# A change to a kernel

A Trainium2 kernel in raw Bass. Each change is traced through the code before it is run; then its result is given, and at the end why.

## The inputs

From the reference program:

~~~python
D_MODEL = 1024
BATCH = 1
SEQ = 256
DEPTH = 2
CHUNK = 64
N_MIXERS = 3
ALPHA = (2.0 * DEPTH) ** 0.25
BETA = (8.0 * DEPTH) ** -0.25
LN_EPS = 1e-5
RMS_EPS = 1e-6
SC_WIDTH = 3
MLA_HEADS = 8
QK_NOPE = 128
QK_ROPE = 64
V_HEAD = 128
Q_LORA = 3 * D_MODEL // 8
KV_LORA = D_MODEL // 4
ROPE_THETA = 10000.0
Q_BLOCK = 128
CONF_WIDTH = 31
D_FF = 4 * D_MODEL
N_A = len(range(0, DEPTH, N_MIXERS))
N_B = len(range(1, DEPTH, N_MIXERS))
N_C = len(range(2, DEPTH, N_MIXERS))
DEPTH_2 = 1
LEFT_CHUNKS = 8
BAND = LEFT_CHUNKS + 1
EPS = 1e-5
D_FF_2 = 2816
SSD_HEADS = 16
SSD_HEAD_DIM = 64
SSD_INNER = SSD_HEADS * SSD_HEAD_DIM
SSD_GROUPS = 2
SSD_STATE = 128
CONV_WIDTH = 4
CONV_DIM = SSD_INNER + 2 * SSD_GROUPS * SSD_STATE
ATT_HEADS = 8
ATT_HEAD_DIM = 64
ATT_INNER = ATT_HEADS * ATT_HEAD_DIM
MAX_REL = 256
MIX_WIDTH = SSD_INNER + ATT_INNER
PROJ_DIM = SSD_INNER + CONV_DIM + SSD_HEADS + 3 * ATT_INNER
_drawn_inputs = setup_inputs
def setup_inputs(seed=0):
    out = dict(first_inputs(seed))
    for name, value in second_inputs(seed + 1).items():
        if name != "x":
            out[name + "_2"] = value
    return out
def setup_inputs(seed=0):
    import zlib
    import numpy as np
    out = dict(_drawn_inputs(seed))
    spreads = {}
    factors = {'mla_g_q': 8.0,
     'mla_g_kv': 8.0,
     'ffn1_norm_2': 5.394,
     'mix_norm_2': 2.936,
     'conv_b_2': 15.315,
     'ssd_norm_2': 27.529,
     'rel_bias_2': 26.563,
     'ffn2_norm_2': 23.028,
     'final_norm_2': 22.773,
     'd_skip_2': 46.108}
    for name, (base, spread) in spreads.items():
        noise = np.random.default_rng([zlib.crc32(name.encode()), seed]).standard_normal(out[name].shape)
        drawn = base * np.exp(spread * noise) if base else spread * noise
        out[name] = __import__('jax').numpy.asarray(drawn.astype(out[name].dtype))
    for name, factor in factors.items():
        out[name] = (out[name] * factor).astype(out[name].dtype)
    return out
~~~

## The kernel

This version passes the check below. Parts that the changes do not touch are left out, as marked.

~~~python
from contextlib import ExitStack
import numpy as np
import concourse.bass as bass
from concourse import mybir
F32 = mybir.dt.float32
F32R = mybir.dt.float32r
BF16 = mybir.dt.bfloat16
ACT = mybir.ActivationFunctionType
ALU = mybir.AluOpType
AX_X = mybir.AxisListType.X
P = 128
TOKENS = 256
TILES = TOKENS // P
D = 1024
KD = D // P
HALF = 512
CHUNK_F = 256
CT = CHUNK_F // P
RING = 4
# ... lines 20 to 26 left out
D_FF = 4096
D_FF_2 = 2816
HEADS = 8
NOPE, ROPE, Q_LORA, KV_LORA = 128, 64, 384, 256
# ... lines 31 to 47 left out
ROWS = ROW_XBC_B + XT
C_ID, C_TRI, C_AFTER, C_SWAP, C_COS, C_SIN = 0, 128, 256, 384, 512, 768
C_ALL = 1024
def shape_constants():
# ... lines 52 to 57 left out
    for d in range(P):
        src, sign = (d + h, -1.0) if d % ROPE < h else (d - h, 1.0)
# ... lines 60 to 65 left out
def two_blocks(nc, t, consts, out):
    FF_CHUNKS = D_FF // CHUNK_F
    SG_CHUNKS = D_FF_2 // CHUNK_F
    SC_CHUNKS = D // CHUNK_F
    N_SC = 4 * SC_CHUNKS
    N_FF = 2 * FF_CHUNKS
    N_MLA = 4 + 4 + 2 + 4
    N_SG = 3 * SG_CHUNKS
    MLP_PASSES, GLU_PASSES = (FF_CHUNKS - 4) // 2, (SG_CHUNKS - 3) // 4
    N_HY = 2 + 1 + 6 + 4 + 4 + 6
    S_SC = 0
    DOWN = [S_SC + n for n in (9, 13, 14, 15)]
    S_FF = [S_SC + N_SC, S_SC + N_SC + N_FF + N_MLA]
    S_MLA = S_FF[0] + N_FF
    S_SG = [S_FF[1] + N_FF, S_FF[1] + N_FF + N_SG + N_HY]
    S_HY = S_SG[0] + N_SG
# ... lines 82 to 86 left out
    DQ, KV, UQ, UK, UV, WO = S_MLA, S_MLA + 2, S_MLA + 4, S_MLA + 8, S_MLA + 9, S_MLA + 10
# ... lines 88 to 95 left out
    HV, HX, HQK, HZ, HWO = S_HY, S_HY + 3, S_HY + 9, S_HY + 13, S_HY + 17
# ... lines 97 to 104 left out
    with ExitStack() as ctx:
# ... lines 106 to 112 left out
        x_tok = sb("x_tok", [P, TILES, D])
        normed = sb("normed", [P, TILES, D])
        x_parts = sb("x_parts", [P, KD, 2, TOKENS], F32R)
        xh, xl = x_parts[:, :, 0, :], x_parts[:, :, 1, :]
        hh = sb("hh", [P, 2 * CT, TOKENS], F32R)
        hl = sb("hl", [P, 2 * CT, TOKENS], F32R)
        tmp_a = sb("tmp_a", [P, HALF])
        tmp_b = sb("tmp_b", [P, HALF])
        tmp_c = sb("tmp_c", [P, HALF])
        tmp_d = sb("tmp_d", [P, HALF])
        gain = sb("gain", [P, D])
        bias = sb("bias", [P, D])
        gain2 = sb("gain2", [P, D])
        cst = sb("cst", [P, C_ALL])
        rows = sb("rows", [ROWS, P])
        cols = sb("cols", [P, ROWS])
        zeros = sb("zeros", [P, HALF], BF16)
# ... lines 130 to 139 left out
        acc = ctx.enter_context(nc.psum_tensor("acc", [P, 4, HALF], F32))
        up_banks = ctx.enter_context(nc.psum_tensor("up", [P, 4, HALF], F32))
        up = [up_banks[:, i, :] for i in range(4)]
        ident = cst[:, C_ID:C_ID + P]
        tri = cst[:, C_TRI:C_TRI + P]
        after = cst[:, C_AFTER:C_AFTER + P]
# ... lines 146 to 148 left out
        at = [0]
# ... lines 150 to 166 left out
        at[0] = 0
# ... lines 168 to 183 left out
        y_tok = normed
        z_gate = (bias, xdt_end)
        def adt_tile(tile):
# ... lines 187 to 192 stand in the diff
        first_landed, first_hi, first_lo = sem("first_landed"), sem("first_hi"), sem("first_lo")
        x_landed = [sem(f"x_landed{i}") for i in range(TILES)]
        landed = [sem(f"landed{i}") for i in range(RING)]
        hi_done, lo_done, slab_used = sem("hi_done"), sem("lo_done"), sem("slab_used")
        act_step, dve_step, pool_step = sem("act_step"), sem("dve_step"), sem("pool_step")
        cols_turned, cols_ready, pool_ready = sem("cols_turned"), sem("cols_ready"), sem("pool_ready")
        class Sems:
            def __init__(self, part, names):
                self.s = {n: sem(f"{part}_{n}") for n in names.split()}
            def __getitem__(self, n):
                return self.s[n]
        NORMS = 8
        norm = [Sems(f"norm{b}", "rows rstd tok" + " stat" * (b <= 4) + " resid squares" * (b >= 4)) if b else None for b in range(NORMS)]
        turned, operand_high, operand_low, acc_part, seeded = (
            sem("turned"), sem("operand_high"), sem("operand_low"), sem("acc_part"), sem("seeded"))
# ... lines 208 to 213 left out
        hy = Sems("hy", "rows tap0 conv xbc dt_abs dt_exp adt qk_out v_out cum_ps cum_out cum_rows cum_kept cum_wide0 cum_wide1 decays "
                        "xs_ps xs_out y_skip xdt hank bias_ready cb_ps cb_act cb seg exp seg_w y_ps off_ps off_taken "
                        "y_sum z_gate y_gated sumsq rstd y_n y_ps_t y_hi y_lo gate")
# ... lines 217 to 232 left out
        def pair(a):
            return a.rearrange("p (f n) -> p f n", f=CT)
# ... lines 235 to 248 left out
        def _(sp):
# ... lines 250 to 274 left out
            def mlp_weights(i):
                w1, w2 = up_chunks(t["ff_w1"][i]), down_chunks(t["ff_w2"][i])
                first = up_view(t["ff_w1"][i])
# ... lines 278 to 283 left out
                with sp.Fori(0, MLP_PASSES) as it:
                    for j in range(4):
                        sp.wait_ge(lo_done, 4 * it + (s + 3 + j - RING + 1))
                        chunk = 2 * it + (0, 3, 1, 4)[j]
# ... lines 288 to 382 left out
        def _(pool):
# ... lines 384 to 482 left out
        def _(act):
# ... lines 484 to 488 left out
            def copy(dst, src, **kw):
                return nc.scalar.activation(dst, src, ACT.Copy, **kw)
            def round_slab(m):
                if m >= N_SLABS:
                    return
                act.wait_ge(landed[m % RING], landed_at[m])
                if m >= RING:
                    act.wait_ge(slab_used, m - RING + 1)
                copy(weight_hi[:, m % RING, 0:width[m]], raw[:, m % RING, 0:width[m]]).then_inc(hi_done, 1)
            def round_slab_at(m, off):
# ... lines 499 to 515 stand in the diff
                copy(acc[:, n, :], x_tok[:, tile, h * HALF:(h + 1) * HALF], scale=factor).then_inc(seeded, 1)
# ... lines 517 to 524 stand in the diff
                    else:
                        act.wait_ge(slab_used, last + 1)
# ... lines 527 to 537 stand in the diff
                    nc.scalar.activation(normed[:, tile, c], x_tok[:, tile, c], ACT.Square, scale=float(D) ** -0.5,
                                         accum_out=mean_sq[:, tile, h:h + 1]).then_inc(norm[b]["squares"], 1)
            operand_hi(0)
            act.wait_ge(first_landed, 16)
            copy(columns(weight_hi, 0), columns(raw, 0)).then_inc(first_hi, 1)
            act.wait_ge(landed[0], landed_at[0])
            copy(columns(weight_hi, 1), columns(raw, 1)).then_inc(hi_done, 1)
# ... lines 545 to 583 left out
            def first_chunks(n, s, k, func, src_ready, factor):
# ... lines 585 to 595 left out
                for tile in range(TILES):
                    act.wait_ge(fresh["turned"], TILES * n + tile + 1)
# ... lines 598 to 601 left out
                round_slab(s + 5)
            def mlp_part(i, b):
# ... lines 604 to 611 stand in the diff
                round_slab(s + 6)
                with act.Fori(0, MLP_PASSES) as it:
                    for j in range(4):
                        n = s + 3 + j
                        par = j // 2
# ... lines 617 to 623 stand in the diff
                            small_out(1 - par)
                            round_slab_at(n + RING, 4 * it)
# ... lines 626 to 648 stand in the diff
                round_slab(s + 6)
                act.wait_ge(q["summed"], 2 * before + 1)
                gate()
                def chunk(off, c, j, rounded):
                    n = s + 3 + j
                    act.wait_ge(slab_used, off + (n + 1))
# ... lines 655 to 661 stand in the diff
                    act.wait_ge(slab_used, off + (n + 3))
# ... lines 663 to 666 left out
                def c_par(j):
                    return j // 3 % 2
                with act.Fori(0, GLU_PASSES) as it:
                    for j in range(0, 12, 3):
                        rounded = lambda m: round_slab_at(m, 12 * it)
                        chunk(12 * it, 4 * it + j // 3, j, rounded)
                        next_gate(12 * it, 4 * it + j // 3, j, rounded)
                n = s + N_SG - 6
                act.wait_ge(slab_used, n + 1)
# ... lines 676 to 682 stand in the diff
                act.wait_ge(q["summed"], 2 * (before + SG_CHUNKS - 1) - 1)
# ... lines 684 to 697 stand in the diff
                                     acc[:, 2 * tile, 0:Q_LORA], ACT.Square, scale=float(Q_LORA) ** -0.5,
                                     accum_out=sumsq[:, tile:tile + 1]).then_inc(mla["sumsq"], 1)
            round_slab(DQ + RING)
# ... lines 701 to 736 left out
            def attention(i, scale, maxima, prob, s_tile, t_bank, o_hi, o_tiles, lag):
# ... lines 738 to 756 left out
                def output(h):
                    if h >= lag:
                        g = h - lag
                        act.wait_ge(q["o_ps"], g + 1)
                        dst, src = o_tiles(g)
# ... lines 762 to 764 left out
            for h in range(HEADS + 3):
                output_a(h)
                heads_a(h)
                if h == 1:
                    act.wait_ge(slab_used, UV + 1)
                    copy(v_a[:, 0, :].rearrange("p (h n) -> p h n", h=2), acc[:, 0:2, :]).then_inc(mla["v0"], 1)
                if 2 <= h <= 5:
                    act.wait_ge(mla["v0"], 1)
                    act.wait_ge(mla["v1"], 1)
                    seed(h - 2, (norm[2]["tok"], 2 * TILES), ALPHA)
                if h in (6, 7):
# ... lines 776 to 788 stand in the diff
            round_slab(HV + RING)
            round_slab(HV + 1 + RING)
            act.wait_ge(hy["dt_abs"], 1)
            nc.scalar.activation(dt_work[:, 2, :], dt_work[:, 1, :], ACT.Exp).then_inc(hy["dt_exp"], 1)
            act.wait_ge(hy["rows"], 64)
# ... lines 794 to 815 left out
            def keys_queries(j):
                act.wait_ge(slab_used, HQK + j + 1)
                part = slice(CT * (j % 2), CT * (j % 2) + CT)
                src = up[2 + j % 2][:, :].rearrange("p (f n) -> p f n", f=CT)
# ... lines 820 to 873 left out
            round_slab(HZ + 3 + RING)
            round_slab(HWO + RING)
            for g in range(4):
# ... lines 877 to 888 stand in the diff
            vec = nc.vector
# ... lines 890 to 893 left out
            def rest(dst, whole, high):
                return vec.tensor_tensor(dst, whole, high.bitcast(F32), ALU.subtract)
            def split_slab(m):
                if m >= N_SLABS:
                    return
                dve.wait_ge(hi_done, m + 1)
                w = width[m]
                rest(weight_lo[:, m % RING, 0:w], raw[:, m % RING, 0:w], weight_hi[:, m % RING, 0:w])\
                    .then_inc(lo_done, 1)
# ... lines 903 to 907 left out
            def halves(a):
                return a.rearrange("p (h n) -> p h n", h=2)
            def operand_lo(b, tiles=range(TILES)):
                for tile in tiles:
                    for h in range(2):
                        g = 2 * tile + h
                        dve.wait_ge(operand_high, 4 * b + g + 1)
                        rest(xl[:, 4 * h:4 * h + 4, tile * P:(tile + 1) * P],
                             up[g][:, :].rearrange("p (k n) -> p k n", k=4),
                             xh[:, 4 * h:4 * h + 4, tile * P:(tile + 1) * P]).then_inc(operand_low, 1)
            def product_done(b, tile, h, last):
                if tile == 0:
                    dve.wait_ge(acc_part, 2 * (b - 1) + 1)
                elif h == 0:
                    dve.wait_ge(acc_part, 2 * (b - 1) + 2)
# ... lines 923 to 939 stand in the diff
                        ins = vec.scalar_tensor_tensor(x[:, c], acc[:, 2 * tile + h, :], mean_var[:, tile, 0:1], gain[:, c],
                                                       ALU.subtract, ALU.mult)
                    then(ins)
                    dve.wait_ge(norm[b]["rstd"], roots[tile])
# ... lines 944 to 949 stand in the diff
                    x = x_tok[:, tile, HALVES[h]]
                    product_done(b, tile, h, last)
                    vec.scalar_tensor_tensor(x, acc[:, n, :], factor, x, ALU.mult, ALU.add)\
                        .then_inc(norm[b]["resid"], 1)
            def rms_norm(b, row, roots, rows_landed, tiles=range(TILES), of_acc=False):
# ... lines 955 to 962 stand in the diff
                                                 row[:, c], ALU.mult, ALU.mult).then_inc(norm[b]["tok"], 1)
            operand_lo(0)
            dve.wait_ge(first_hi, 1)
            rest(columns(weight_lo, 0), columns(raw, 0), columns(weight_hi, 0)).then_inc(first_lo, 1)
            dve.wait_ge(hi_done, 1)
            rest(columns(weight_lo, 1), columns(raw, 1), columns(weight_hi, 1)).then_inc(lo_done, 1)
# ... lines 969 to 1002 left out
            layer_norm(1, S_SC + N_SC - 1, 32, "tok")
# ... lines 1004 to 1009 stand in the diff
                    dve.wait_ge(fresh["act"], TILES * n + tile + 1)
                    a = (tmp_a, tmp_b)[tile][:, 0:k * P]
                    b = acc[:, tile, k * P:2 * k * P] if both else a
                    vec.tensor_tensor((tmp_c, tmp_d)[tile][:, 0:k * P], a, b, ALU.mult).then_inc(fresh["hidden"], 1)
# ... lines 1014 to 1019 left out
            def mlp_part(i):
                s, q, before = S_FF[i], mlp, i * (FF_CHUNKS - 2)
                def squared(c, par):
                    vec.tensor_tensor(pair(tmp_b[:, :]), main_part(2 * par), pair(tmp_a[:, :]), ALU.add)\
                        .then_inc(q["summed"], 1)
                    dve.wait_ge(q["summed"], c)
                    vec.scalar_tensor_tensor(tmp_c[:, :], tmp_b[:, :], 0.0, tmp_b[:, :], ALU.max, ALU.mult)\
                        .then_inc(q["squared"], 1)
                first_chunks(i, s, 4, False, q["chunk"])
                dve.wait_ge(q["small_out"], before + 1)
                squared(before + 1, 0)
                split_slab(s + 6)
                with dve.Fori(0, MLP_PASSES) as it:
                    for j in range(4):
                        n = s + 3 + j
                        par = j // 2
                        if j % 2 == 0:
                            dve.wait_ge(q["hidden_hi"], 2 * it + (before + 1 + par))
                            hidden_lo(par, tmp_c).then_inc(q["chunk"], 1)
                        else:
                            dve.wait_ge(q["small_out"], 2 * it + (before + 2 + par))
                            squared(2 * it + (before + 2 + par), 1 - par)
                        split_slab_at(n + RING, 4 * it)
                n = s + N_FF - 5
                dve.wait_ge(q["hidden_hi"], before + FF_CHUNKS - 3)
                hidden_lo(0, tmp_c).then_inc(q["chunk"], 1)
# ... lines 1046 to 1055 stand in the diff
                    dve.wait_ge(q["small_out"], n)
                    vec.tensor_tensor(pair(t[:, :]), main_part(b), pair(t[:, :]), ALU.add).then_inc(q["summed"], 1)
                def gated(c):
                    dve.wait_ge(q["gate"], c)
                    dve.wait_ge(q["summed"], 2 * c)
                    vec.tensor_tensor(tmp_d[:, :], tmp_b[:, :], tmp_c[:, :], ALU.mult).then_inc(q["hidden"], 1)
# ... lines 1062 to 1064 left out
                def chunk(c, j, split):
                    n = s + 3 + j
                    par = (j // 3 + 1) % 2
# ... lines 1068 to 1082 left out
                n, c = s + N_SG - 6, before + SG_CHUNKS - 2
                chunk(SG_CHUNKS - 3, 12 * GLU_PASSES, split_slab)
                summed(2 * c + 1, 0, tmp_a)
# ... lines 1086 to 1097 stand in the diff
            dve.wait_ge(mla["rows"], 32)
            dve.wait_ge(mla["rstd"], 1)
# ... lines 1100 to 1146 left out
            def attention(i, prob, s_bank, row_max, o_part, o_lo, o_hi, lag, late=False):
                q = att[i]
                def step(h, between=None):
# ... lines 1150 to 1161 left out
                    for g in range(max(h - lag - (late and h == HEADS), 0), h - lag + (not late or h != HEADS - 1)):
                        dve.wait_ge(q["o_hi"], g + 1)
                        dst, src = o_part(g)
# ... lines 1165 to 1168 left out
            for h in range(HEADS + 3):
                heads_a(h)
                if h == 1:
                    dve.wait_ge(slab_used, UV + 1)
                    vec.tensor_copy(halves(v_a[:, 1, :]), acc[:, 2:4, :]).then_inc(mla["v1"], 1)
                if h in (7, 8):
                    split_slab((UK, UV)[h - 7] + RING)
            split_slab(WO + RING)
            split_slab(WO + 1 + RING)
# ... lines 1178 to 1190 stand in the diff
            for tile in range(TILES):
                vec.tensor_copy(v_b[:, tile, VDT // 2:], acc[:, 2 * tile + 1, 0:ATT_INNER - VDT // 2])\
# ... lines 1193 to 1195 left out
            x_dt, neg_abs, e_dt, z_dt, z2_dt, series, dt, _, adt, exp_a = [dt_work[:, i, :] for i in range(10)]
            minus_adt = z_dt
            dve.wait_ge(hy["rows"], 64)
# ... lines 1199 to 1316 left out
            split_slab(HWO + RING)
            for g in range(4):
                tile, f = g % 2, g // 2
# ... lines 1320 to 1332 stand in the diff
        def _(pe):
            mm = nc.tensor.matmul
            def weights(m, off=0):
                pe.wait_ge(lo_done, off + (m + 1))
# ... lines 1337 to 1387 left out
            def token_block(dst, s_h, s_l, w_h, w_l, first, last):
                open_group = dict(skip_group_check=True)
                for d, h, l in zip(dst, w_h, w_l):
                    mm(d, s_h, h, start=first, stop=False, **open_group)
                    mm(d, s_h, l, start=False, stop=False, **open_group)
                for d, h in zip(dst, w_h):
                    ins = mm(d, s_l, h, start=False, stop=last, **open_group)
                return ins
# ... lines 1396 to 1402 stand in the diff
                for j in range(k_tiles):
                    if j and between:
                        between()
# ... lines 1406 to 1428 stand in the diff
                for h in range(2):
                    if b:
                        pe.wait_ge(norm[b]["tok"], 2 * tile + h + 1)
                    for j in range(4):
                        f = (4 * h + j) * P
                        ins = nc.tensor.transpose(up[2 * tile + h][:, j * P:(j + 1) * P], src[:, tile, f:f + P], ident)
                    ins.then_inc(turned, 1)
# ... lines 1436 to 1442 left out
            for c in range(SC_CHUNKS):
# ... lines 1444 to 1463 left out
                if c >= 2:
                    weights(m)
                    pe.wait_ge(sc["chunk"], c - 1)
                    pe.wait_ge(seeded, 4)
# ... lines 1468 to 1474 stand in the diff
                def pieces(j, f):
                    at = (f - k_tiles[j][0]) * n * len(dst)
                    return [(d, slice(at + i * n, at + (i + 1) * n)) for i, d in enumerate(dst)]
                for j, ks in enumerate(k_tiles):
                    weights(m + j)
                    for f in ks:
                        if f % 4 == 0:
                            pe.wait_ge(operand_high, 4 * b + 2 * tile + f // 4 + 1)
# ... lines 1483 to 1493 left out
                    if tile:
                        ins.then_inc(slab_used, 1)
# ... lines 1496 to 1502 stand in the diff
                def turn_hidden():
                    for tile in range(TILES):
                        pe.wait_ge(fresh["hidden"], TILES * n + tile + 1)
# ... lines 1506 to 1508 left out
                        ins.then_inc(fresh["turned"], 1)
                weights(s + 2)
                wide_product(s + 2, 0, turn_hidden)
# ... lines 1512 to 1518 stand in the diff
                    for j in range(4):
                        m = s + 3 + j
                        weights(m, 4 * it)
                        if j % 2:
                            wide_product(m, (2, 0)[j // 2])
                        else:
                            pe.wait_ge(q["chunk"], 2 * it + (before + 1 + j // 2))
                            down_product(m, *hidden(j // 2), CT)
                m = s + N_FF - 5
                weights(m)
                pe.wait_ge(q["chunk"], before + FF_CHUNKS - 3)
# ... lines 1530 to 1541 stand in the diff
                    weights(m, off)
                    pe.wait_ge(q["chunk"], c + (before + 2))
                    wide_product(m, 2)
                    weights(m + 1, off)
                    down_product(m + 1, *hidden(par), CT)
                def next_gate(off, c, m):
                    weights(m + 2, off)
                    pe.wait_ge(q["summed"], 2 * c + (sums + 1))
                    wide_product(m + 2, 0)
                with pe.Fori(0, GLU_PASSES) as it:
                    for j in range(4):
                        up_and_down(12 * it, 4 * it + j, s + 3 + 3 * j, j % 2)
                        next_gate(12 * it, 4 * it + j, s + 3 + 3 * j)
                m, c = s + N_SG - 6, SG_CHUNKS - 3
                weights(m)
                pe.wait_ge(q["chunk"], c + (before + 2))
                wide_product(m, 2)
                weights(m + 1)
                pe.wait_ge(q["summed"], 2 * c + (sums + 1))
                wide_product(m + 1, 0)
# ... lines 1562 to 1573 stand in the diff
                        c = k * step
                        cut = slice(tile * P, (tile + 1) * P)
                        ins = token_block([dst(tile)], xh[:, x_tile + k, cut], xl[:, x_tile + k, cut],
# ... lines 1577 to 1598 left out
            for g in range(3):
                pe.wait_ge(mla["latent"], TILES if g < 2 else 2 * TILES)
                blocks = (((0, 0), (0, 1), (1, 0), (1, 1)), ((2, 0), (2, 1)), ((0, 0), (0, 1), (1, 0), (1, 1)))[g]
                src = latent_kv if g == 2 else latent_q
# ... lines 1603 to 1659 left out
            def mla_score(h, tile, dst):
                queries, keys = slice(tile * P, (tile + 1) * P), slice(0, (tile + 1) * P)
                mm(dst, q_nope[:, h, queries], k_nope[:, h, keys], start=True, stop=False, skip_group_check=True)
                mm(dst, q_rot[:, h // 2, queries], k_rot[:, h % 2, keys], start=False, stop=False, skip_group_check=True)
# ... lines 1664 to 1670 stand in the diff
            pe.wait_ge(mla["rotated"], 6)
# ... lines 1672 to 1677 left out
            for k in range(KKV):
                for tile in range(TILES):
                    cut = slice(tile * P, (tile + 1) * P)
# ... lines 1681 to 1695 left out
            for g in range(HEADS + 1):
                if g == 1:
                    step(g, values_ready)
                elif g in (6, 8):
# ... lines 1700 to 1709 stand in the diff
            fresh_product(5, HV, VDT_K, [acc[:, n, 0:VDT // 2] for n in (2, 3)], VDT // 2, 1)
            for j in range(6):
                weights(HX + j)
# ... lines 1713 to 1799 left out
            def first_tile():
                pe.wait_ge(hy["z_gate"], 4 * TILES)
                pe.wait_ge(hy["y_sum"], 2 + 4)
                weights(HWO)
# ... lines 1804 to 1810 stand in the diff
                for n in range(2 * TILES):
# ... lines 1812 to 1819 left out
            weights(HWO + 1)
# ... lines 1821 to 1830 stand in the diff
    "mla_w_uk", "mla_w_uv", "mla_w_o", "ff_w1", "ff_w2", "ln_mix_g", "ln_mix_b", "ln_ff_g", "ln_ff_b",
# ... lines 1832 to 1847 left out
~~~

## The check

Each version is built for the chip and then run in the instruction-level simulator with its race detector on. The run must end, and the outputs must be finite and agree with the reference within bounds. A version can fail by a data race, a semaphore race, a deadlock, NaN or inf, wrong values, a read of memory that it has not written, or a refusal by the build. The simulator fills memory that was never written with NaN and refuses most reads of bytes that still belong to an earlier tile. The race detector takes semaphore waits and drains, with what follows from them, as order. Queue order serves between TensorE's matmuls and transposes, except in the row-tile case below; on another engine it does not order a compute instruction's write after an earlier compute instruction's read, whatever the distance. It also counts as data races, when nothing orders them, two engines on one PSUM bank and 32-partition quadrant, reads included; two matmuls from different row tiles of one tiling mode into one bank and quadrant; and two Pool instructions in which different Q7 cores both read or both write the same 16 partitions, the cores being counted from each operand's start partition. A wait on an engine's compute instruction covers its earlier compute instructions. Most reads of SBUF or PSUM bytes last written under another tensor's name are refused, padding included.

## Change 1, to the kernel above

~~~diff
--- before.py
+++ after.py
@@ -187,6 +187,7 @@
             return dt_work[:, 8, tile * SSD_HEADS:(tile + 1) * SSD_HEADS]
         def cum_head(tile, h):
             return dt_work[:, 4, tile * SSD_HEADS + h:tile * SSD_HEADS + h + 1]
+        end_hi, end_lo = xh[:, 0:2 * CT, P:TOKENS], xl[:, 0:2 * CT, P:TOKENS]
         head_max = sb("head_max", [P, 2, HEADS, 2])
         head_sum = sb("head_sum", [P, 2, HEADS, 2])
         ident_landed, const_landed, out_landed = sem("ident_landed"), sem("const_landed"), sem("out_landed")
@@ -499,17 +500,13 @@
                 act.wait_ge(landed[m % RING], off * (16 // RING) + landed_at[m])
                 act.wait_ge(slab_used, off + (m - RING + 1))
                 copy(weight_hi[:, m % RING, 0:width[m]], raw[:, m % RING, 0:width[m]]).then_inc(hi_done, 1)
-            def operand_hi(b, between=(), first=None):
-                for g in range(4):
-                    tile, h = g // 2, g % 2
-                    act.wait_ge(turned, 4 * b + g + 1)
-                    copy(xh[:, 4 * h:4 * h + 4, tile * P:(tile + 1) * P],
-                         up[g][:, :].rearrange("p (k n) -> p k n", k=4)).then_inc(operand_high, 1)
-                    if g == 1 and first:
-                        first()
-                    if g == 1:
-                        for m in between:
-                            round_slab(m)
+            def operand_hi(b, tiles=range(TILES)):
+                for tile in tiles:
+                    for h in range(2):
+                        g = 2 * tile + h
+                        act.wait_ge(turned, 4 * b + g + 1)
+                        copy(xh[:, 4 * h:4 * h + 4, tile * P:(tile + 1) * P],
+                             up[g][:, :].rearrange("p (k n) -> p k n", k=4)).then_inc(operand_high, 1)
             def seed(n, src_ready, factor):
                 tile, h = n // 2, n % 2
                 act.wait_ge(*src_ready)
@@ -517,8 +514,8 @@
             def keep_residual(n):
                 c = slice((n % 2) * HALF, (n % 2 + 1) * HALF)
                 copy(x_tok[:, n // 2, c], acc[:, n, :], scale=0.5).then_inc(norm[5]["resid"], 1)
-            def acc_squares(b, last, keep):
-                for n in range(2 * TILES):
+            def acc_squares(b, last, parts):
+                for n in parts:
                     tile, h = n // 2, n % 2
                     if n < 3:
                         act.wait_ge(acc_part, 2 * (b - 1) + 1 + tile)
@@ -527,11 +524,8 @@
                     nc.scalar.activation(normed[:, tile, h * HALF:(h + 1) * HALF], acc[:, n, :], ACT.Square,
                                          scale=float(D) ** -0.5, accum_out=mean_sq[:, tile, h:h + 1])\
                         .then_inc(norm[b]["squares"], 1)
-                    if keep and n in (1, 2):
-                        for m in range(2 * n - 2, n + 1):
-                            keep_residual(m)
-            def mean_squares(b):
-                for n in range(2 * TILES):
+            def mean_squares(b, parts):
+                for n in parts:
                     tile, h = n // 2, n % 2
                     c = slice(h * HALF, (h + 1) * HALF)
                     act.wait_ge(norm[b]["resid"], n + 1)
@@ -604,8 +598,10 @@
                 s, q, before = S_FF[i], mlp, i * (FF_CHUNKS - 2)
                 def small_out(par):
                     copy(pair(tmp_a[:, :]), small_part(2 * par)).then_inc(q["small_out"], 1)
-                def hidden_hi(par):
-                    copy(hh[:, CT * par:CT * par + CT, :], pair(tmp_c[:, :])).then_inc(q["hidden_hi"], 1)
+                def hidden_hi(dst):
+                    copy(dst, pair(tmp_c[:, :])).then_inc(q["hidden_hi"], 1)
+                def end_hidden_hi():
+                    copy(end_hi, tmp_c[:, :].rearrange("p (k n) -> p k n", k=2 * CT)).then_inc(q["hidden_hi"], 1)
                 first_chunks(i, s, 4, ACT.Relu, (norm[b]["tok"], 2 * TILES), ALPHA)
                 act.wait_ge(slab_used, s + 3)
                 small_out(0)
@@ -617,7 +613,7 @@
                         if j % 2 == 0:
                             round_slab_at(n + RING, 4 * it)
                             act.wait_ge(q["squared"], 2 * it + (before + 1 + par))
-                            hidden_hi(par)
+                            hidden_hi(hh[:, CT * par:CT * par + CT, :])
                         else:
                             act.wait_ge(slab_used, 4 * it + (n + 1))
                             act.wait_ge(q["summed"], 2 * it + (before + 1 + par))
@@ -626,23 +622,23 @@
                 n = s + N_FF - 5
                 round_slab(n + RING)
                 act.wait_ge(q["squared"], before + FF_CHUNKS - 3)
-                hidden_hi(0)
+                hidden_hi(hh[:, 0:CT, :])
                 act.wait_ge(slab_used, n + 2)
                 act.wait_ge(q["summed"], before + FF_CHUNKS - 3)
                 small_out(1)
+                act.wait_ge(q["squared"], before + FF_CHUNKS - 2)
+                end_hidden_hi()
                 round_slab(n + 1 + RING)
-                act.wait_ge(slab_used, n + 3)
-                act.wait_ge(q["squared"], before + FF_CHUNKS - 2)
-                hidden_hi(1)
-                round_slab(n + 2 + RING)
             def glu_part(i, b):
                 s, q, before = S_SG[i], glu, i * (SG_CHUNKS - 1)
                 def small_out(dst, b):
                     copy(pair(dst[:, :]), small_part(b)).then_inc(q["small_out"], 1)
                 def gate():
                     nc.scalar.activation(tmp_c[:, :], tmp_a[:, :], ACT.Silu).then_inc(q["gate"], 1)
-                def hidden_hi(par):
-                    copy(hh[:, CT * par:CT * par + CT, :], pair(tmp_d[:, :])).then_inc(q["hidden_hi"], 1)
+                def hidden_hi(dst):
+                    copy(dst, pair(tmp_d[:, :])).then_inc(q["hidden_hi"], 1)
+                def end_hidden_hi():
+                    copy(end_hi, tmp_d[:, :].rearrange("p (k n) -> p k n", k=2 * CT)).then_inc(q["hidden_hi"], 1)
                 first_chunks(2 + i, s, CT, ACT.Silu, (norm[b]["resid"], 2 * TILES), 2.0)
                 act.wait_ge(slab_used, s + 3)
                 small_out(tmp_a, 0)
@@ -655,7 +651,8 @@
                     small_out(tmp_b, 2)
                     rounded(n + RING)
                     act.wait_ge(q["hidden"], c + (before + 1))
-                    hidden_hi((c_par(j) + 1) % 2)
+                    par = (c_par(j) + 1) % 2
+                    hidden_hi(hh[:, CT * par:CT * par + CT, :])
                     rounded(n + 1 + RING)
                 def next_gate(off, c, j, rounded):
                     n = s + 3 + j
@@ -676,7 +673,7 @@
                 small_out(tmp_b, 2)
                 round_slab(n + RING)
                 act.wait_ge(q["hidden"], before + SG_CHUNKS - 2)
-                hidden_hi(1)
+                hidden_hi(hh[:, CT:2 * CT, :])
                 act.wait_ge(slab_used, n + 2)
                 small_out(tmp_a, 0)
                 round_slab(n + 1 + RING)
@@ -684,14 +681,18 @@
                 gate()
                 act.wait_ge(slab_used, n + 3)
                 small_out(tmp_b, 2)
+                act.wait_ge(q["hidden"], before + SG_CHUNKS - 1)
+                end_hidden_hi()
                 round_slab(n + 2 + RING)
-                act.wait_ge(q["hidden"], before + SG_CHUNKS - 1)
-                act.wait_ge(slab_used, n + 4)
-                hidden_hi(0)
-                round_slab(n + 3 + RING)
-            operand_hi(1, [S_FF[0] + 2])
+            operand_hi(1, [0])
+            round_slab(S_FF[0] + 2)
+            operand_hi(1, [1])
             mlp_part(0, 1)
-            operand_hi(2, [S_MLA + 2, S_MLA + 3])
+            round_slab(S_MLA + 1)
+            operand_hi(2, [0])
+            round_slab(S_MLA + 2)
+            round_slab(S_MLA + 3)
+            operand_hi(2, [1])
             act.wait_ge(slab_used, DQ + 2)
             for tile in range(TILES):
                 nc.scalar.activation((tmp_a, tmp_b)[tile][:, 0:Q_LORA],
@@ -776,13 +777,28 @@
                     round_slab((UK, UV)[h - 6] + RING)
             round_slab(WO + RING)
             round_slab(WO + 1 + RING)
-            operand_hi(3, [S_FF[1] + 2])
+            operand_hi(3, [0])
+            round_slab(S_FF[1] + 2)
+            operand_hi(3, [1])
             mlp_part(1, 3)
-            mean_squares(4)
-            operand_hi(4, [S_SG[0] + 2])
+            round_slab(S_SG[0] + 1)
+            mean_squares(4, (0, 1))
+            operand_hi(4, [0])
+            round_slab(S_SG[0] + 2)
+            mean_squares(4, (2, 3))
+            operand_hi(4, [1])
             glu_part(0, 4)
-            acc_squares(5, S_HY - 1, True)
-            operand_hi(5, [S_HY + 2, S_HY + 3], lambda: keep_residual(3))
+            acc_squares(5, S_HY - 1, (0, 1))
+            keep_residual(0)
+            keep_residual(1)
+            round_slab(S_HY + 1)
+            operand_hi(5, [0])
+            round_slab(S_HY + 2)
+            acc_squares(5, S_HY - 1, (2, 3))
+            keep_residual(2)
+            keep_residual(3)
+            round_slab(S_HY + 3)
+            operand_hi(5, [1])
             for tile in range(TILES):
                 act.wait_ge(slab_used, HV + 3)
                 copy(v_b[:, tile, 0:VDT // 2], acc[:, 2 * tile, 0:VDT // 2]).then_inc(hy["v_out"], 1)
@@ -877,12 +893,16 @@
                 act.wait_ge(hy["y_ps_t"], g + 1)
                 copy(xh[:, 4 * (g // 2):4 * (g // 2) + 4, (g % 2) * P:(g % 2 + 1) * P],
                      up[g][:, :].rearrange("p (k n) -> p k n", k=4)).then_inc(hy["y_hi"], 1)
-            for j in (1, 2, 3):
+            for j in (1, 2):
                 round_slab(HWO + j + RING)
-            mean_squares(6)
-            operand_hi(6, [S_SG[1] + 2])
+            mean_squares(6, (0, 1))
+            round_slab(S_SG[1] + 1)
+            operand_hi(6, [0])
+            mean_squares(6, (2, 3))
+            round_slab(S_SG[1] + 2)
+            operand_hi(6, [1])
             glu_part(1, 6)
-            acc_squares(7, S_SG[1] + N_SG - 1, False)
+            acc_squares(7, S_SG[1] + N_SG - 1, range(4))
         @block.vector
         def _(dve):
             steps = [0]
@@ -923,17 +943,19 @@
                 else:
                     dve.wait_ge(slab_used, last + 1)
             HALVES = (slice(0, HALF), slice(HALF, D))
-            def layer_norm(b, last, rows_landed, ready, middle=None, roots=(1, 2)):
+            def layer_norm(b, last, rows_landed, ready, behind_first=None, before_sum=None, behind_sum=None, roots=(1, 2)):
                 for tile in range(TILES):
                     x = x_tok[:, tile, :]
                     for h, c in enumerate(HALVES):
+                        if tile and h and before_sum:
+                            before_sum()
                         product_done(b, tile, h, last)
                         ins = vec.bn_stats(stat[:, tile, h, :], acc[:, 2 * tile + h, :])
                     then(ins)
                     vec.bn_aggr(mean_var[:, tile, :], stat[:, tile, :, :].rearrange("p a b -> p (a b)"))\
                         .then_inc(norm[b]["stat"], 1)
-                    if tile and middle:
-                        middle()
+                    if tile and behind_sum:
+                        behind_sum()
                     dve.wait_ge(norm[b]["rows"], rows_landed)
                     dve.wait_ge(norm[b]["stat"], tile + 1)
                     for h, c in enumerate(HALVES):
@@ -944,6 +966,8 @@
                     for c in HALVES:
                         vec.scalar_tensor_tensor(x[:, c], x[:, c], rstd[:, tile:tile + 1], bias[:, c],
                                                  ALU.mult, ALU.add).then_inc(norm[b][ready], 1)
+                    if tile == 0 and behind_first:
+                        behind_first()
             def add_product(b, last, factor, parts=range(2 * TILES)):
                 for n in parts:
                     tile, h = n // 2, n % 2
@@ -955,8 +979,6 @@
                 for tile in tiles:
                     dve.wait_ge(norm[b]["rstd"], roots[tile])
                     dve.wait_ge(norm[b]["rows"], rows_landed)
-                    if b == 5:
-                        dve.wait_ge(norm[b]["resid"], 2 * tile + 2)
                     for h, c in enumerate(HALVES):
                         src = acc[:, 2 * tile + h, :] if of_acc else x_tok[:, tile, c]
                         vec.scalar_tensor_tensor(normed[:, tile, c], src, rstd[:, 2 + tile:3 + tile],
@@ -1004,6 +1026,8 @@
             operand_lo(1)
             def hidden_lo(par, whole):
                 return rest(hl[:, CT * par:CT * par + CT, :], pair(whole[:, :]), hh[:, CT * par:CT * par + CT, :])
+            def end_rest(whole):
+                return rest(end_lo, whole[:, :].rearrange("p (k n) -> p k n", k=2 * CT), end_hi)
             def first_chunks(n, s, k, both, ready):
                 split_slab(s + 2)
                 for tile in range(TILES):
@@ -1046,10 +1070,9 @@
                 split_slab(n + RING)
                 dve.wait_ge(q["small_out"], before + FF_CHUNKS - 2)
                 squared(before + FF_CHUNKS - 2, 1)
+                dve.wait_ge(q["hidden_hi"], before + FF_CHUNKS - 2)
+                end_rest(tmp_c).then_inc(q["chunk"], 1)
                 split_slab(n + 1 + RING)
-                dve.wait_ge(q["hidden_hi"], before + FF_CHUNKS - 2)
-                hidden_lo(1, tmp_c).then_inc(q["chunk"], 1)
-                split_slab(n + 2 + RING)
             def glu_part(i):
                 s, q, before = S_SG[i], glu, i * (SG_CHUNKS - 1)
                 def summed(n, b, t):
@@ -1086,12 +1109,11 @@
                 split_slab(n + 1 + RING)
                 summed(2 * c + 2, 2, tmp_b)
                 gated(c + 1)
+                dve.wait_ge(q["hidden_hi"], c + 1)
+                end_rest(tmp_d).then_inc(q["chunk"], 1)
                 split_slab(n + 2 + RING)
-                dve.wait_ge(q["hidden_hi"], c + 1)
-                hidden_lo(0, tmp_d).then_inc(q["chunk"], 1)
-                split_slab(n + 3 + RING)
             mlp_part(0)
-            layer_norm(2, S_MLA - 1, 32, "tok", lambda: operand_lo(2, [0]))
+            layer_norm(2, S_MLA - 1, 32, "tok", lambda: split_slab(S_MLA + 1), behind_sum=lambda: operand_lo(2, [0]))
             operand_lo(2, [1])
             split_slab(S_MLA + 2)
             split_slab(S_MLA + 3)
@@ -1178,13 +1200,17 @@
             layer_norm(3, WO + 3, 32, "tok")
             operand_lo(3)
             mlp_part(1)
-            layer_norm(4, S_SG[0] - 1, 48, "resid", lambda: rms_norm(4, gain2[:, :], (2, 4), 48, [0]), (1, 3))
+            layer_norm(4, S_SG[0] - 1, 48, "resid", lambda: split_slab(S_SG[0] + 1),
+                       lambda: rms_norm(4, gain2[:, :], (2, 4), 48, [0]), roots=(1, 3))
+            operand_lo(4, [0])
             rms_norm(4, gain2[:, :], (2, 4), 48, [1])
-            operand_lo(4)
+            operand_lo(4, [1])
             glu_part(0)
-            rms_norm(5, gain[:, :], (1, 2), 16, of_acc=True)
+            rms_norm(5, gain[:, :], (1, 2), 16, [0], of_acc=True)
+            split_slab(HV + 1)
             operand_lo(5, [0])
             split_slab(HV + 2)
+            rms_norm(5, gain[:, :], (1, 2), 16, [1], of_acc=True)
             split_slab(HV + 3)
             operand_lo(5, [1])
             dve.wait_ge(slab_used, HV + 3)
@@ -1320,13 +1346,15 @@
                 dve.wait_ge(hy["y_hi"], g + 1)
                 rest(xl[:, 4 * f:4 * f + 4, tile * P:(tile + 1) * P], up[g][:, :].rearrange("p (k n) -> p k n", k=4),
                      xh[:, 4 * f:4 * f + 4, tile * P:(tile + 1) * P]).then_inc(hy["y_lo"], 1)
-            for j in (1, 2, 3):
+            for j in (1, 2):
                 split_slab(HWO + j + RING)
-            add_product(6, HWO + 5, 1.0, range(3))
+            add_product(6, HWO + 5, 1.0, (0, 1))
             rms_norm(6, gain[:, :], (1, 2), 16, [0])
-            add_product(6, HWO + 5, 1.0, [3])
+            split_slab(S_SG[1] + 1)
+            add_product(6, HWO + 5, 1.0, (2, 3))
+            operand_lo(6, [0])
             rms_norm(6, gain[:, :], (1, 2), 16, [1])
-            operand_lo(6)
+            operand_lo(6, [1])
             glu_part(1)
             rms_norm(7, gain[:, :], (1, 2), 16, of_acc=True)
         @block.tensor
@@ -1396,7 +1424,7 @@
             def down_block(m, s_h, s_l, j, tile, halves, first, last):
                 cut = slice(tile * P, (tile + 1) * P)
                 c = [slice(j * D + h * HALF, j * D + (h + 1) * HALF) for h in halves]
-                return token_block([acc[:, 2 * tile + h, :] for h in halves], s_h(j)[:, cut], s_l(j)[:, cut],
+                return token_block([acc[:, 2 * tile + h, :] for h in halves], s_h(j, cut), s_l(j, cut),
                                    [weight_hi[:, m % RING, x] for x in c], [weight_lo[:, m % RING, x] for x in c],
                                    first, last)
             def down_product(m, s_h, s_l, k_tiles, between=None):
@@ -1406,23 +1434,28 @@
                     for tile in range(TILES):
                         ins = down_block(m, s_h, s_l, j, tile, (0, 1), False, False)
                 ins.then_inc(slab_used, 1)
-            def last_products(b, k_tiles, slabs):
-                for tile, halves in ((0, (0, 1)), (1, (0,)), (1, (1,))):
-                    for n, (m, s_h, s_l, ready) in enumerate(slabs):
-                        if tile == 0:
-                            weights(m)
-                            ready()
-                        for j in range(k_tiles):
-                            ins = down_block(m, s_h, s_l, j, tile, halves, False, (n, j) == (len(slabs) - 1, k_tiles - 1))
-                        if tile and halves == (1,):
-                            ins.then_inc(slab_used, 1)
-                    if halves != (1,):
-                        ins.then_inc(acc_part, 1)
+            def last_products(b, k_tiles, slabs, before=None, turn=None):
+                def run(tile, n, halves, last):
+                    m, s_h, s_l, _ = slabs[n]
+                    for j in range(k_tiles):
+                        if tile and (n, halves[0], j) == before:
+                            turn()
+                        ins = down_block(m, s_h, s_l, j, tile, halves, False, last and j == k_tiles - 1)
+                    return ins
+                end = len(slabs) - 1
+                for n, (m, _, _, ready) in enumerate(slabs):
+                    weights(m)
+                    ready()
+                    ins = run(0, n, (0, 1), n == end)
+                ins.then_inc(acc_part, 1)
+                for n in range(end):
+                    run(1, n, (0, 1), False).then_inc(slab_used, 1)
+                run(1, end, (0,), True).then_inc(acc_part, 1)
+                run(1, end, (1,), True).then_inc(slab_used, 1)
             def hidden(par, j0=0):
-                return (lambda j: hh[:, CT * par + j0 + j, :]), (lambda j: hl[:, CT * par + j0 + j, :])
-            def keep_warm(n):
-                for _ in range(n):
-                    mm(up[3][:, :], zeros[:, 0:P], zeros[:, :], start=True, stop=True)
+                return (lambda j, cut: hh[:, CT * par + j0 + j, cut]), (lambda j, cut: hl[:, CT * par + j0 + j, cut])
+            def end_hidden():
+                return (lambda j, cut: end_hi[:, TILES * j + cut.start // P, :]), (lambda j, cut: end_lo[:, TILES * j + cut.start // P, :])
             def turn_tile(b, src, tile):
                 if b == 0:
                     pe.wait_ge(x_landed[tile], 16)
@@ -1468,7 +1501,7 @@
                     down_product(m, *hidden(c % 2), CT)
                     m += 1
             last_products(1, CT, [(m + j, *hidden(j), lambda c=SC_CHUNKS - 1 + j: pe.wait_ge(sc["chunk"], c))
-                                  for j in range(2)])
+                                  for j in range(2)], (1, 1, 1), lambda: turn_tile(1, x_tok, 0))
             def fresh_product(b, m, k_tiles, dst, n, tile, middle=lambda: None):
                 open_group = dict(skip_group_check=True)
                 cut = slice(tile * P, (tile + 1) * P)
@@ -1496,7 +1529,6 @@
                 return ins
             BY_FOUR = (range(0, 4), range(4, KD))
             def first_chunks(n, b, src, s, k, ready):
-                turn_tile(b, src, 0)
                 fresh_product(b, s, BY_FOUR, [acc[:, 0, :]], HALF, 0, lambda: turn_tile(b, src, 1))\
                     .then_inc(fresh["sum"], 1)
                 fresh_product(b, s, BY_FOUR, [acc[:, 1, :]], HALF, 1)
@@ -1512,7 +1544,7 @@
                 pe.wait_ge(seeded, 4 * SEEDS[n] + 4)
                 pe.wait_ge(*ready)
             SEEDS = (1, 3, 4, 5)
-            def mlp_part(i, b, src):
+            def mlp_part(i, b, src, at, turn):
                 s, q, before = S_FF[i], mlp, i * FF_CHUNKS
                 first_chunks(i, b - 1, src, s, 4, (q["chunk"], before + 2))
                 with pe.Fori(0, MLP_PASSES) as it:
@@ -1530,12 +1562,9 @@
                 down_product(m, *hidden(0), CT)
                 weights(m + 1)
                 wide_product(m + 1, 2)
-                weights(m + 2)
-                pe.wait_ge(q["chunk"], before + FF_CHUNKS - 2)
-                down_product(m + 2, *hidden(1), CT)
-                last_products(b, CT, [(m + 3, *hidden(0), lambda: pe.wait_ge(q["chunk"], before + FF_CHUNKS - 1)),
-                                      (m + 4, *hidden(1), lambda: pe.wait_ge(q["chunk"], before + FF_CHUNKS))])
-            def glu_part(i, b, src):
+                last_products(b, CT, [(m + 2 + n, *rows, lambda c=before + FF_CHUNKS - 2 + n: pe.wait_ge(q["chunk"], c))
+                                      for n, rows in enumerate((hidden(1), hidden(0), end_hidden()))], at, turn)
+            def glu_part(i, b, src, at=None, turn=None):
                 s, q, before, sums = S_SG[i], glu, i * (SG_CHUNKS + 1), 2 * i * (SG_CHUNKS - 1)
                 first_chunks(2 + i, b - 1, src, s, CT, (q["chunk"], before + 2))
                 def up_and_down(off, c, m, par):
@@ -1562,12 +1591,9 @@
                 weights(m + 2)
                 pe.wait_ge(q["summed"], 2 * c + (sums + 2))
                 wide_product(m + 2, 2)
-                weights(m + 3)
-                down_product(m + 3, *hidden(0), CT)
-                last_products(b, CT, [(m + 4, *hidden(1), lambda: pe.wait_ge(q["chunk"], before + SG_CHUNKS)),
-                                      (m + 5, *hidden(0), lambda: pe.wait_ge(q["chunk"], before + SG_CHUNKS + 1))])
-            mlp_part(0, 2, x_tok)
-            turn_tile(2, x_tok, 0)
+                last_products(b, CT, [(m + 3 + n, *rows, lambda c=before + SG_CHUNKS - 1 + n: pe.wait_ge(q["chunk"], c))
+                                      for n, rows in enumerate((hidden(0), hidden(1), end_hidden()))], at, turn)
+            mlp_part(0, 2, x_tok, (2, 0, 0), lambda: turn_tile(2, x_tok, 0))
             def token_product(m, dst, n, step, k_tiles, x_tile, first, last, tiles=range(TILES)):
                 for tile in tiles:
                     for k in range(k_tiles):
@@ -1664,7 +1690,7 @@
                 return mm(dst[:, tile * P + P - ATTN_CHUNK:tile * P + P], mask_row[:, :], mask_ones[:, :], start=False,
                           stop=True, skip_group_check=True)
             def latent_rows(c):
-                return (lambda j: xh[:, CT * c + j, :]), (lambda j: xl[:, CT * c + j, :])
+                return (lambda j, cut: xh[:, CT * c + j, cut]), (lambda j, cut: xl[:, CT * c + j, cut])
             def heads_out(c):
                 pe.wait_ge(att[0]["o_lo"], CT * c + 2)
             pe.wait_ge(pool_ready, 4)
@@ -1700,10 +1726,11 @@
                     step(g, lambda: first_rows((g - 6) // 2))
                 else:
                     step(g)
-            last_products(3, CT, [(WO + c, *latent_rows(c), lambda c=c: heads_out(c)) for c in (2, 3)])
-            mlp_part(1, 4, x_tok)
-            glu_part(0, 5, normed)
-            turn_tile(5, normed, 0)
+            last_products(3, CT, [(WO + c, *latent_rows(c), lambda c=c: heads_out(c)) for c in (2, 3)],
+                          (1, 1, 1), lambda: turn_tile(3, x_tok, 0))
+            mlp_part(1, 4, x_tok, None, None)
+            turn_tile(4, normed, 0)
+            glu_part(0, 5, normed, (1, 0, 1), lambda: turn_tile(5, normed, 0))
             pe.wait_ge(norm[5]["resid"], TILES)
             fresh_product(5, HV, VDT_K, [acc[:, n, 0:VDT // 2] for n in (0, 1)], VDT // 2, 0, lambda: turn_tile(5, normed, 1))
             pe.wait_ge(norm[5]["resid"], 2 * TILES)
@@ -1804,7 +1831,7 @@
                 pe.wait_ge(att[1]["o_lo"], 4)
                 first_rows_of(0)
             def head_rows(c):
-                return (lambda j: hh[:, CT * c + j, :]), (lambda j: hl[:, CT * c + j, :])
+                return (lambda j, cut: hh[:, CT * c + j, cut]), (lambda j, cut: hl[:, CT * c + j, cut])
             step(HEADS - 1)
             step(HEADS, first_tile)
             def turn_y():
@@ -1821,10 +1848,10 @@
             pe.wait_ge(att[1]["o_lo"], HEADS)
             down_product(HWO + 1, *head_rows(1), CT, between=turn_y)
             pe.wait_ge(hy["y_lo"], 2)
-            for c in range(2):
-                weights(HWO + 2 + c)
-                down_product(HWO + 2 + c, *latent_rows(c), CT)
-            last_products(6, CT, [(HWO + 2 + c, *latent_rows(c), lambda: pe.wait_ge(hy["y_lo"], 4)) for c in (2, 3)])
+            weights(HWO + 2)
+            down_product(HWO + 2, *latent_rows(0), CT)
+            last_products(6, CT, [(HWO + 2 + c, *latent_rows(c), lambda c=c: pe.wait_ge(hy["y_lo"], 4 if c > 1 else 2))
+                                  for c in (1, 2, 3)], (2, 0, 0), lambda: turn_tile(6, normed, 0))
             glu_part(1, 7, normed)
 _NAMES = [
     "x", "sc_w_in", "sc_conv_w", "sc_w_out", "mla_w_dq", "mla_g_q", "mla_w_uq", "mla_w_dkv", "mla_g_kv",
~~~

### Trace

1. The hunks, in order.
 - `end_hi, end_lo`: new views of xh/xl, k 0..3, columns 128..255.
 - `operand_hi`, `acc_squares`, `mean_squares`: now take tile or part lists; `keep_residual` and slab rounding move to the callers.
 - ACT `mlp_part`/`glu_part`: the last hidden chunk goes to `end_hi`; the trailing `round_slab` leaves the function.
 - ACT's calls around norms 1 to 6 are rewritten; HWO+3+RING becomes S_SG[1]+1.
 - DVE `layer_norm` gets hooks; `rms_norm` loses its `b == 5` wait on `norm[5]["resid"]`.
 - DVE `end_rest` writes `end_lo`; `split_slab` calls move; norm 5 is split by tile.
 - PE `down_block` calls `s_h(j, cut)`; `last_products` takes up to three slabs and an embedded `turn_tile` into up[0] and up[1]; `keep_warm` goes.

2. Does the new layout address the right rows? `end_hidden_hi` views tmp_c's 512 columns as 4 × 128. Column f·256 + tile·128 becomes k = 2f + tile. PE reads `end_hi[:, TILES * j + cut.start // P, :]`: j=1, tile=1 gives 3, j=0, tile=0 gives 0. All lambdas shown (`hidden`, `latent_rows`, `head_rows`, `end_hidden`) take `(j, cut)`. Agrees.

3. Is xh free when `end_hi` is written? In the MLP, n = s+27 with N_FF = 32; slab n+1 is the last `wide_product`, the last xh reader. ACT has passed `act.wait_ge(slab_used, n + 2)`. In the GLU the last wide slab is n+2, and ACT has passed `slab_used, n + 3`. `end_rest` waits on `hidden_hi`, so xl inherits that order. Later, `operand_hi(2, [0])` writes columns 0..127 only, disjoint from `end_hi`; the tile 1 write waits on `turned` from transposes queued behind PE's last reads. Free.

4. Slab counts. For the MLP, last slabs are n+2, n+3, n+4 with chunk waits FF_CHUNKS-2, -1, 0 and operands hidden(1), hidden(0), end: the former waits and contents. Slab n+4 needs `round_slab(n + RING)`, which sits before the end code. For the GLU, m+3, m+4, m+5 wait for SG_CHUNKS-1, SG_CHUNKS, SG_CHUNKS+1. `slab_used` still rises once per slab in order. The removed `round_slab(n + 2 + RING)` is s+33 = S_MLA+1, which is rounded by the caller and split by `behind_first`.

5. Can the embedded transpose deadlock at norm 2? `turn_tile(2, x_tok, 0)` runs at (2,0,0) and waits for tok 1 and 2. DVE makes these from acc_part 3, which is raised after tile 0. `split_slab(S_MLA + 1)` needs slab n+2 used, raised by `run(1, 0, ...)` before the transpose. DVE's tile 1 statistics then need acc_part 4, after the transpose. No cycle. At norm 6, S_SG[1]+1 = HWO+7 needs slab HWO+3, released by `run(1, 0)` before the turn at (2,0,0); `resid` 1 and 2 come from acc_part 11. No cycle either.

6. Norm 4: ACT rounds S_SG[0]+1, squares parts 0 and 1 on resid 1 and 2, then waits on `turned`. DVE's `before_sum` runs `rms_norm(4, ..., [0])`, giving tok 1 and 2; PE turns; ACT continues with parts 2 and 3, on which rms tile 1 depends. The chain advances.

7. Bank use of the embedded turns: up[0] and up[1] were last filled by a wide product whose readers, `small_out` and the `summed` adds, precede the `q["chunk"]` increments PE waits on before tile 0's last slab. Tile 0's norm reads acc banks 0 and 1 while PE is in 2 and 3. Covered.

8. Norm 5 lost a wait. What did `dve.wait_ge(norm[b]["resid"], 2 * tile + 2)` order? For b=5, `rms_norm(..., of_acc=True)` has DVE read `acc[:, 2 * tile + h, :]`. ACT's `copy(x_tok[:, n // 2, c], acc[:, n, :], scale=0.5)` reads the same acc banks. The check counts two engines on one bank and quadrant as a race, reads included. The Trainium skill's PSUM page likewise reports a collision for a ScalarE read beside a VectorE read.

9. Does something else order the pair? ACT for tile 0 issues `acc_squares(5, ..., (0, 1))` (squares 1 and 2), then `keep_residual(0)`, `keep_residual(1)` (resid 1 and 2), then `round_slab(S_HY + 1)`. DVE issues `rms_norm(5, gain[:, :], (1, 2), 16, [0], of_acc=True)`, which waits for rstd 1 and rows 16, then `split_slab(HV + 1)`. Rows is a landing count. rstd is made in lines left out; the mean of squares it needs is complete at squares 2, before either `keep_residual`. Waiting on squares covers ACT's earlier work, not the two copies behind it.

10. Could slab waits stand in? `split_slab(HV + 1)` waits for hi_done of a round placed behind `keep_residual(1)`, so it would order tile 0, but it stands after the norm's reads. For tile 1, `split_slab(HV + 2)` precedes the norm, but its round precedes `acc_squares(..., (2, 3))`; `split_slab(HV + 3)`, behind `keep_residual(3)`, again comes after `rms_norm(5, ..., [1])`. In the reverse direction, nothing makes ACT wait for a tile's `tok` before that tile's copies. PE's `pe.wait_ge(norm[5]["resid"], TILES)` orders only PE's writes to acc.

11. So DVE's read of acc[:, 0, :] and ACT's copy out of acc[:, 0, :] are unordered on the printed lines, and likewise banks 1, 2 and 3. Values would be the same in a simulator that merely reads, so the race detector speaks first. One escape is an unseen resid wait in the rstd producer, for which the arithmetic has no need.

12. Forecast: slab counts, operand layout and the embedded transposes hold. The removed `resid` wait leaves two engines reading one PSUM bank unordered in norm 5 on every schedule, so a data race is expected.

Verdict before the run: it fails with a data race (chance of passing: 12 in 100).

### Result

The version failed with a data race.

~~~text
PsumBankConflict: PSUM bank conflict (core 0): DVE READ(acc) and the earlier Activation READ(acc) both use PSUM bank 0, partitions 0-31, and nothing orders them: the earlier instruction is Activation instruction #354 and engine DVE is only synchronized with Activation instructions through #353.
Prior Instruction I-1474 : ACT Activation out=[dt.float32@x_tok_set:[[2048, 128], [1, 512]]] in=[dt.float32@acc_set:[[2048, 128], [1, 512]], 0, 0.5, 0] func=ActivationFunctionType.Copy  update:S[norm5_resid]++1
Current Instruction I-2713 : DVE TensorScalarPtr wait:S[norm5_rows]>=16 out=[dt.float32@normed_set:[[2048, 128], [1, 512]]] in=[dt.float32@acc_set:[[2048, 128], [1, 512]], dt.float32@rstd_set+2:[[4, 128], [1, 1]], dt.float32@gain_set:[[1024, 128], [1, 512]]] op0=AluOpType.mult reverse0=False op1=AluOpType.mult reverse1=False apply_transpose=False is_tensor_scalar_addr=False is_scalar_tensor_tensor=True is_tensor_tensor_scan=False negate_second_output=False  update:S[norm5_tok]++1
~~~

## Trying a fix

Steps 8 to 11 found this fault. Activation #354 (I-1474) is `keep_residual(0)`, raising `norm5_resid`; the DVE, known through #353, reads acc bank 0 in `rms_norm(5, ...)`. The removed wait for resid 2, then 4, must return before the norm's reads in both tiles.

~~~diff
--- before.py
+++ after.py
@@ -980,4 +980,6 @@
                     dve.wait_ge(norm[b]["rstd"], roots[tile])
                     dve.wait_ge(norm[b]["rows"], rows_landed)
+                    if b == 5:
+                        dve.wait_ge(norm[b]["resid"], 2 * tile + 2)
                     for h, c in enumerate(HALVES):
                         src = acc[:, 2 * tile + h, :] if of_acc else x_tok[:, tile, c]
~~~

Resid 2 and 4 cover the copies out of banks 0 and 1, then 2 and 3. `keep_residual(0)` and `keep_residual(1)` stand before `operand_hi(5, [0])`, so tile 0 makes no cycle. Copies 2 and 3 need tile 0's turn and the last slabs, neither of which needs tile 1's norm. The remaining risk is a second fault in the rewritten order that the first one hid. Chance of passing: 87 in 100.

The patched version passed the check.

The run confirms that the restored wait removes the reported conflict, and it showed no second fault or deadlock; the patched version was not run on a chip. The patch cures the fault. It gives up the overlap between the DVE's reads and ACT's copies of a tile, including the read of one bank beside the copy out of the tile's other bank. The rest of the change stays, and the printed code shows no other place to mend.

## Why change 1 failed

The rule that decides the case is that two engines on one PSUM bank and quadrant must be ordered even if both only read. It comes from the check. In the passing kernel the deleted wait on `norm[5]["resid"]` kept that order. The Trainium skill's PSUM page reports wrong read data for overlapping ScalarE and VectorE reads, so on a chip the data can be wrong when the two overlap. Not run on a chip.

The trace in hindsight. Steps 8 to 10 decided it.

Step 7 is false in part: "up[0] and up[1] were last filled by a wide product" does not hold for the norm 6 turn. There ACT copies `up[g]` after `hy["y_ps_t"]`, and the last PE wait is `hy["y_lo"]` at 4, not `q["chunk"]`. That place is still covered, since `y_lo` follows those reads. Nor does it hold for the norm 3 turn: `turn_tile(2, x_tok, 0)` has written up[0] and up[1] since the MLP's wide products, and PE's waits there are on `att[0]["o_lo"]`, not `q["chunk"]`. The last readers there stand in lines left out; the patched version keeps that turn and passed. The norm 1 turn is not covered by that reason either: PE waits there on `sc["chunk"]`, and the readers of up[0] and up[1] stand in lines left out; the patched version keeps that turn too.

Steps 9 and 11 rested on the left-out producer of `rstd`. The message settles that doubt for bank 0: DVE is synchronized through #353 only. It does not report the other banks.

To carry over. When a change deletes a wait while reordering, look for two engines that both only read one PSUM bank in the same 32-partition quadrant: such a pair needs an order, and a wait placed after the reads does not supply it.
